# A change to a kernel

A Trainium2 kernel in raw Bass. Each change is traced through the code before it is run; then its result is given, and at the end why.

## The inputs

From the reference program:

~~~python
D_MODEL = 1024
BATCH = 1
SEQ = 512
DEPTH = 2
GRID_W = 64
CTX_LEN = 256
EPS = 1e-6
ADA_SCALE = 0.5
HEAD_DIM = 128
BLOCK = 128
A_Q_HEADS = 8
A_KV_HEADS = 2
A_REP = A_Q_HEADS // A_KV_HEADS
WINDOW = 128
B_Q_HEADS = 8
B_KV_HEADS = 2
B_REP = B_Q_HEADS // B_KV_HEADS
ROPE_THETA = 10000.0
A_Q = A_Q_HEADS * HEAD_DIM
A_KV = A_KV_HEADS * HEAD_DIM
B_Q = B_Q_HEADS * HEAD_DIM
B_KV = B_KV_HEADS * HEAD_DIM
ATTN_SPLITS = [A_Q, A_KV, A_KV, A_Q, B_Q, B_KV, B_KV, B_Q]
ATTN_IN = sum(ATTN_SPLITS)
ATTN_WIDTH = A_Q + B_Q
D_INNER = 2 * D_MODEL
SSM_HEAD_DIM = 64
SSM_HEADS = D_INNER // SSM_HEAD_DIM
SSM_GROUPS = 8
D_STATE = 128
D_CONV = 3
SSM_CHUNK = 128
CONV_DIM = D_INNER + 2 * SSM_GROUPS * D_STATE
SSM_SPLITS = [D_INNER, CONV_DIM, 2 * SSM_HEADS]
SSM_IN = sum(SSM_SPLITS)
kernel_name = "hybrid_ctx_prefix_attn_ssd_backbone"
_drawn_inputs = setup_inputs
def setup_inputs(seed: int = 0) -> dict:
    key = jax.random.key(seed)
    ks = jax.random.split(key, 24)
    na = (DEPTH + 1) // 2
    ns = DEPTH // 2
    nrm = lambda k, shape, scale: jax.random.normal(k, shape, jnp.float32) * scale
    dt0 = jnp.exp(jax.random.uniform(ks[16], (ns, 2, SSM_HEADS), jnp.float32, math.log(1e-3), math.log(1e-1)))
    return {
        "x": nrm(ks[0], (BATCH, SEQ, D_MODEL), 1.0),
        "c": nrm(ks[1], (BATCH, D_MODEL), 1.0),
        "ctx": nrm(ks[2], (BATCH, CTX_LEN, D_MODEL), 1.0),
        "c_ctx": nrm(ks[3], (D_MODEL,), 1.0),
        "w_ada": nrm(ks[4], (DEPTH, D_MODEL, 3 * D_MODEL), ADA_SCALE * D_MODEL ** -0.5),
        "b_ada": nrm(ks[5], (DEPTH, 3 * D_MODEL), 0.01),
        "norm_pre": 1.0 + nrm(ks[6], (DEPTH, D_MODEL), 0.05),
        "norm_post": 1.0 + nrm(ks[7], (DEPTH, D_MODEL), 0.05),
        "attn_w_in": nrm(ks[8], (na, D_MODEL, ATTN_IN), D_MODEL ** -0.5),
        "attn_w_out": nrm(ks[9], (na, ATTN_WIDTH, D_MODEL), ATTN_WIDTH ** -0.5),
        "attn_sink": nrm(ks[10], (na, A_Q_HEADS), 0.5),
        "attn_q_norm": 1.0 + nrm(ks[11], (na, HEAD_DIM), 0.05),
        "attn_k_norm": 1.0 + nrm(ks[12], (na, HEAD_DIM), 0.05),
        "ssm_w_in": nrm(ks[13], (ns, D_MODEL, SSM_IN), D_MODEL ** -0.5),
        "ssm_conv_w": nrm(ks[14], (ns, D_CONV, CONV_DIM), D_CONV ** -0.5),
        "ssm_conv_b": nrm(ks[15], (ns, CONV_DIM), 0.01),
        "ssm_dt_bias": dt0 + jnp.log(-jnp.expm1(-dt0)),
        "ssm_a_log": jnp.log(jax.random.uniform(ks[17], (ns, 2, SSM_HEADS), jnp.float32, 1.0, 16.0)),
        "ssm_d": 1.0 + nrm(ks[18], (ns, SSM_HEADS), 0.1),
        "ssm_norm": 1.0 + nrm(ks[19], (ns, D_INNER), 0.05),
        "ssm_w_out": nrm(ks[20], (ns, D_INNER, D_MODEL), D_INNER ** -0.5),
    }
def setup_inputs(seed=0):
    import zlib
    import numpy as np
    out = dict(_drawn_inputs(seed))
    spreads = {}
    factors = {'b_ada': 2.812,
     'norm_post': 2.793,
     'attn_sink': 8.0,
     'attn_q_norm': 8.0,
     'attn_k_norm': 8.0,
     'ssm_conv_b': 8.0,
     'ssm_d': 4.044,
     'ssm_norm': 4.054}
    for name, (base, spread) in spreads.items():
        noise = np.random.default_rng([zlib.crc32(name.encode()), seed]).standard_normal(out[name].shape)
        drawn = base * np.exp(spread * noise) if base else spread * noise
        out[name] = __import__('jax').numpy.asarray(drawn.astype(out[name].dtype))
    for name, factor in factors.items():
        out[name] = (out[name] * factor).astype(out[name].dtype)
    return out
~~~

## The kernel

This version passes the check below. Parts that the changes do not touch are left out, as marked.

~~~python
import concourse.bass as bass
from concourse import mybir
from contextlib import ExitStack
P = 128
D_MODEL, SEQ, CTX = 1024, 512, 256
TOK = CTX + SEQ
TT = TOK // P
CT = CTX // P
KT = D_MODEL // P
EPS = 1e-6
HEADS = 16
GROUPS = 4
# ... lines 13 to 17 left out
SSM_GROUPS = 8
SSM_HEADS = 32
GH = SSM_HEADS // SSM_GROUPS
HD = 64
GW = GH * HD
LT = SEQ // P
DIRS = 2
# ... lines 25 to 32 left out
R_LOG, R_EA, R_WE, R_DEC, R_D = 0, 4, 8, 13, 18
TAB_ROWS = 19
STEPS = 5
FWD, BWD = (0, 1, 2, 3, 4), (1, 0, 5, 4, 3)
ROWS = {"sink": (0, 8), "a_log": (8, 72), "dt_bias": (72, 136), "d": (136, 168)}
NROWS = 168
def build(nc, io):
    f32, f32r = mybir.dt.float32, mybir.dt.float32r
    ALU, ACT, AX = mybir.AluOpType, mybir.ActivationFunctionType, mybir.AxisListType
    PE_, V_, A_, G_ = nc.tensor, nc.vector, nc.scalar, nc.gpsimd
# ... lines 43 to 50 left out
    def f(ap):
        return ap.bitcast(f32)
# ... lines 53 to 140 left out
    for name, n in (("U", 3 * TOK + SEQ), ("sz", LT * GW), ("E", DIRS * GH * P), ("y1", 2 * GW), ("y2", GW),
                    ("y3", GW), ("yg", GW)):
# ... lines 143 to 146 left out
    with ExitStack() as s:
        rows1 = sbuf(s, "rows1", [P, NROWS - 8])
        TAB = sbuf(s, "TAB", [P, TAB_ROWS, 2 * SSM_HEADS])
        GP = sbuf(s, "GP", [P, TAB_ROWS, DIRS, GH])
# ... lines 151 to 155 left out
        gsel = sbuf(s, "gsel", [P, DIRS, GH], f32r)
# ... lines 157 to 163 left out
        xt = sbuf(s, "xt", [P, TT, GW])
        xthi = sbuf(s, "xthi", [P, LT, GW], f32r)
        xtlo = sbuf(s, "xtlo", [P, LT, GW], f32r)
# ... lines 167 to 170 left out
        xw = sbuf(s, "xw", [P, 2, DIRS * GW])
        xwhi = sbuf(s, "xwhi", [P, 2, DIRS * GW], f32r)
        xwlo = sbuf(s, "xwlo", [P, 2, DIRS * GW], f32r)
        hcur = sbuf(s, "hcur", [P, DIRS * GW])
        hdec = sbuf(s, "hdec", [P, DIRS * GW])
        Hhi = sbuf(s, "Hhi", [P, LT, DIRS, GW], f32r)
        Hlo = sbuf(s, "Hlo", [P, LT, DIRS, GW], f32r)
        Wm = sbuf(s, "Wm", [P, GH * P])
        Mf = sbuf(s, "Mf", [P, GH * P])
        Mhi = sbuf(s, "Mhi", [P, GH * P], f32r)
        Mlo = sbuf(s, "Mlo", [P, GH * P], f32r)
        xD = sbuf(s, "xD", [P, 2, GW])
        thz = sbuf(s, "thz", [P, LT * GW])
        CTH = sbuf(s, "CTH", [P, TOK])
        yss = sbuf(s, "yss", [P, 2])
        ynm = sbuf(s, "ynm", [P, GW])
# ... lines 187 to 204 left out
    s_weight_hi, s_weight_lo, s_weight_used = sem("weight_hi"), sem("weight_lo"), sem("weight_used")
# ... lines 206 to 251 left out
    W_DT = W_OUT0 + 2 * KT
    W_SSM = W_DT + 1
    W_OUT1 = W_SSM + 6 * SSM_GROUPS
    USES_SSM = [n + 2 * KT // NR for n in USES_OUT0]
    TRI_STEPS = 11
    Q_OUT1 = W_OUT1 - W_SSM
# ... lines 258 to 287 left out
    s_group_columns, s_group_rows = sem("group_columns"), sem("group_rows")
    s_sum_rows = sem("sum_rows")
    s_tokens_transposed, s_tokens_out, s_tokens_hi, s_tokens_lo = sem("tokens_transposed"), sem("tokens_out"), sem("tokens_hi"), sem("tokens_lo")
    s_bc_hi, s_bc_lo = sem("bc_hi"), sem("bc_lo")
    s_z_tanh, s_z_silu = sem("z_tanh"), sem("z_silu")
    s_x_weighted, s_x_weighted_hi, s_x_weighted_lo = sem("x_weighted"), sem("x_weighted_hi"), sem("x_weighted_lo")
    s_state_added, s_state_decayed, s_state_new, s_state_hi, s_state_lo = (sem("state_added"), sem("state_decayed"), sem("state_new"), sem("state_hi"),
                                    sem("state_lo"))
    s_log_decays, s_decays, s_decays_summed, s_cb_decayed, s_cb_decayed_hi, s_cb_decayed_lo = (sem("log_decays"), sem("decays"), sem("decays_summed"),
                                             sem("cb_decayed"), sem("cb_decayed_hi"), sem("cb_decayed_lo"))
    s_y_chunk, s_y_off_scaled, s_y_diag_d, s_y_off_sum, s_y_sum = sem("y_chunk"), sem("y_off_scaled"), sem("y_diag_d"), sem("y_off_sum"), sem("y_sum")
    s_x_d, s_y_gated1, s_y_squares, s_y_variance, s_y_rstd, s_y_normed = (sem("x_d"), sem("y_gated1"), sem("y_squares"), sem("y_variance"),
# ... lines 300 to 313 left out
    def bcast2(ap, n):
        return ap.unsqueeze(2).broadcast_to([P, n, 2])
    block = keep.enter_context(nc.Block())
    @block.sync
    def _(sp):
# ... lines 319 to 346 left out
        for g in range(GROUPS + 1):
# ... lines 348 to 353 left out
            for c in range(2):
                u = 2 * g + 2 + c
                if u < 2 * GROUPS + 2:
                    sp.wait_ge(s_weight_lo, u - 1)
# ... lines 358 to 360 left out
        def head_loads(j):
            for c in range(2):
                sp.wait_ge(s_weight_lo, W_HEAD0 + 2 * (j - 1) + c + 1)
# ... lines 364 to 382 left out
        for c in range(2):
            sp.wait_ge(s_weight_lo, W_OUT0 - 2 + c + 1)
# ... lines 385 to 392 left out
        for c in range(NR, 2 * KT):
# ... lines 394 to 397 left out
            sp.wait_ge(s_weight_lo, W_OUT0 + c - NR + 1)
            sp.dma_start(wraw[:, c % NR], io["w_out0"][c]).then_inc(s_raw_weights_loaded[c % NR], 16)
        sp.wait_ge(s_weight_lo, W_OUT0 + 2 * KT)
        sp.dma_start(wraw[:, NR - 1, :, 0:2 * SSM_HEADS], io["w_dt"]).then_inc(s_raw_weights_loaded[NR - 1], 16)
        def tile_load(q, q3):
            sp.wait_ge(s_weight_lo, W_SSM + q - 2 if not (isinstance(q, int) and q < 3) else W_OUT0 + 2 * KT - 3 + q)
# ... lines 404 to 407 left out
        for t in range(LT):
            sp.dma_start(io["x1_spill"][t], X1[:, CT + t, :]).then_inc(s_x1_stored, 16)
# ... lines 410 to 426 left out
        def out1_load(c):
            if c < NR - 1:
                sp.wait_ge(s_weight_lo, W_OUT1 - 2 + c)
            elif c == NR - 1:
                sp.wait_ge(s_weight_lo, W_DT + 1)
            else:
                sp.wait_ge(s_weight_lo, W_OUT1 + c - NR + 1)
# ... lines 434 to 446 left out
    def window(b, banded):
        if b < CT:
            lo = hi = 0
        elif banded:
            lo, hi = max(0, b - CT - 1), min(LT, b - CT + 2)
# ... lines 452 to 478 left out
    def _(act):
# ... lines 480 to 720 left out
        A_.activation(TAB[:, R_EA:R_EA + LT, :], cF[:, CT:TT, :], ACT.Exp)
        for i in range(STEPS):
            A_.activation(TAB[:, R_DEC + i, 0:SSM_HEADS], cT[:, FWD[i], 0:SSM_HEADS], ACT.Exp)
            last = A_.activation(TAB[:, R_DEC + i, SSM_HEADS:H2_], cT[:, BWD[i], SSM_HEADS:H2_], ACT.Exp)
# ... lines 725 to 751 left out
        def squares(g, c):
            act.wait_ge(s_y_gated1, LT * g + c + 1)
            A_.activation(y1[:, 0:GW], yg, ACT.Square, accum_out=yss[:, 0:1]).then_inc(s_y_squares, 1)
# ... lines 755 to 766 left out
        def decays(g, c):
# ... lines 768 to 770 left out
            for d in range(DIRS):
                for h in range(GH):
                    x = slice((d * GH + h) * P, (d * GH + h + 1) * P)
                    last = A_.activation(E[:, x], psT[:, x], ACT.Exp, bias=GP[:, R_LOG + c, d, h:h + 1])
            last.then_inc(s_decays, 1)
        def weighted_hi(g, i):
            act.wait_ge(s_x_weighted, STEPS * g + i + 1)
            A_.activation(xwhi[:, i % 2], xw[:, i % 2], ACT.Copy).then_inc(s_x_weighted_hi, 1)
# ... lines 779 to 783 left out
        def ssd(g, last):
            G = g + 1
            ps = psT[:, 0:TOK].rearrange("p (t d) -> p t d", t=TT)
            for i in range(3):
                act.wait_ge(s_tokens_transposed, 3 * g + i + 1)
                A_.activation(xt[:, :, i * P:(i + 1) * P] if i < 2 else bthi[:], ps, ACT.Copy).then_inc(s_tokens_out, 1)
            act.wait_ge(s_tokens_out, 3 * g + 2)
            A_.activation(xthi[:], xt[:, CT:TT, :], ACT.Copy).then_inc(s_tokens_hi, 1)
# ... lines 792 to 801 left out
            act.wait_ge(s_group_columns, g + 1)
            decays(g, 0)
            for i in range(STEPS):
                if i + 2 < STEPS:
                    act.wait_ge(s_state_added, STEPS * g + i + 1)
                    weighted_hi(g, i + 2)
                if i:
                    act.wait_ge(s_state_new, STEPS * g + i + 1)
                    A_.activation(Hhi[:, i - 1, 0, :], hcur[:, 0:GW], ACT.Copy)
                    A_.activation(Hhi[:, LT - i, 1, :], hcur[:, GW:2 * GW], ACT.Copy).then_inc(s_state_hi, 1)
# ... lines 812 to 892 left out
    def _(dve):
# ... lines 894 to 920 left out
        for k in range(KT):
# ... lines 922 to 924 left out
            V_.tensor_tensor(hlo[:, k, :], HS0[:, k % 2, :], f(hhi[:, k, :]), ALU.subtract).then_inc(s_h_lo, 1)
# ... lines 926 to 954 left out
        for g in range(GROUPS):
# ... lines 956 to 966 left out
            V_.tensor_tensor(Vlo[:, :, vals], psT[:, 0:TOK].rearrange("p (t d) -> p t d", t=TT),
                             f(Vhi[:, :, vals]), ALU.subtract).then_inc(s_v_lo, 1)
# ... lines 969 to 973 left out
            V_.tensor_tensor(Klo[:, g, :], QR[:], f(Khi[:, g, :]), ALU.subtract).then_inc(s_q_lo, 1)
# ... lines 975 to 982 left out
        def attention(r, last):
            for s in range(SLOTS + 3):
# ... lines 985 to 1022 left out
                if 1 <= s <= SLOTS:
# ... lines 1024 to 1027 left out
                    V_.tensor_tensor(PTlo[:, a // P:TT, q], psT[:, a:TOK].rearrange("p (t q) -> p t q", q=P),
                                     f(PThi[:, a // P:TT, q]), ALU.subtract).then_inc(s_probs_t_lo, 1)
# ... lines 1030 to 1060 left out
        for k in range(HEADS):
            dve.wait_ge(s_y_hi, k + 1)
            V_.tensor_tensor(Ylo[:, k, :], Yraw[:, k % 2, :], f(Yhi[:, k, :]), ALU.subtract).then_inc(s_y_lo, 1)
# ... lines 1064 to 1093 left out
        for t in range(TT):
            out_scaled(0, t, Yo, grow[:, int(t < CT), :])
# ... lines 1096 to 1104 left out
        for k in range(KT):
            dve.wait_ge(s_h_scaled, KT + k + 1)
            V_.tensor_copy(h1hi[:, k, :], HS1[:, k % 2, :]).then_inc(s_h_hi, 1)
            dve.wait_ge(s_h_hi, KT + k + 1)
            V_.tensor_tensor(h1lo[:, k, :], HS1[:, k % 2, :], f(h1hi[:, k, :]), ALU.subtract).then_inc(s_h_lo, 1)
        dve.wait_ge(s_h_lo, KT + KT)
        V_.tensor_scalar(convh[:], cols[:, COLS["conv_w"][0]:COLS["conv_b"][1]], 0.5, None, ALU.mult).then_inc(s_halved_columns, 1)
        V_.tensor_scalar(normh[:], col("ssm_norm", 0, 16), 0.5, None, ALU.mult).then_inc(s_halved_columns, 1)
        def group_taps(g):
            at = convh[:].rearrange("p (j b g) -> p j b g", j=4, b=4)
            V_.tensor_copy(gtap[:, :, 0:2], convh[:].rearrange("p (j b) -> p j b", j=4)[:, :, ds(2 * g, 2)])
            V_.tensor_copy(gtap[:, :, 2:4], at[:, :, 2:4, ds(g, 1)].rearrange("p j b g -> p j (b g)")).then_inc(s_halved_columns, 1)
        dve.wait_ge(s_halved_columns, 2)
        group_taps(0)
        H2_ = 2 * SSM_HEADS
        def outer_taps(g, i, u, ps, n, mid, step, done, k):
            dve.wait_ge(mid, k + 1)
            V_.scalar_tensor_tensor(u[:, 1:n], ps[:, 0:n - 1], tap(0, i), u[:, 1:n], ALU.mult, ALU.add).then_inc(step, 1)
            dve.wait_ge(step, k + 1)
            V_.scalar_tensor_tensor(u[:, 0:n - 1], ps[:, 1:n], tap(2, i), u[:, 0:n - 1], ALU.mult,
                                    ALU.add).then_inc(done, 1)
        def taps_ctx(g, i):
            outer_taps(g, i, U[i], psC, CTX, s_conv_mid_ctx, s_conv_ctx_step, s_conv_ctx, 3 * g + i)
        def taps_lat(g, i):
            outer_taps(g, i, lat(U[i], i), psL[i % 2], SEQ, s_conv_mid_lat, s_conv_lat_step, s_conv_lat, 4 * g + i)
        def silu(g, i):
            dve.wait_ge(s_conv_tanh, 4 * g + i + 1)
            V_.scalar_tensor_tensor(U[i], CTH[:, 0:SEQ if i == 3 else TOK], 1.0, U[i], ALU.add, ALU.mult).then_inc(s_conv_done, 1)
        def rows_b(ap):
            return ap.unsqueeze(1).broadcast_to([P, TT, H2_])
        dve.wait_ge(s_rows_loaded, 16)
        dve.wait_ge(s_x1_stored, 16 * LT)
        dve.wait_ge(s_dt_projected, 2)
        V_.tensor_tensor(dt_x, psT[:, 0:TT * H2_].rearrange("p (t h) -> p t h", t=TT), rows_b(rows1[:, H2_:2 * H2_]),
                         ALU.add).then_inc(s_dt_step, 1)
        dve.wait_ge(s_dt_step, 1)
        V_.scalar_tensor_tensor(dt_nx, dt_x, -1.0, dt_x, ALU.mult, ALU.min).then_inc(s_dt_step, 1)
        dve.wait_ge(s_dt_step, 3)
        V_.tensor_scalar(dt_u, dt_e, 1.0, None, ALU.add).then_inc(s_dt_step, 1)
        dve.wait_ge(s_dt_step, 5)
        V_.scalar_tensor_tensor(dt_e, dt_u, -1.0, dt_e, ALU.add, ALU.subtract).then_inc(s_dt_correction, 1)
        V_.reciprocal(dt_nx, dt_u).then_inc(s_dt_correction, 1)
        dve.wait_ge(s_dt_correction, 2)
        V_.tensor_tensor(dt_e, dt_e, dt_nx, ALU.mult).then_inc(s_dt_correction, 1)
        dve.wait_ge(s_dt_correction, 3)
        V_.tensor_tensor(dt_l, dt_l, dt_e, ALU.subtract).then_inc(s_dt_correction, 1)
        dve.wait_ge(s_dt_correction, 4)
        V_.scalar_tensor_tensor(dt_x, dt_x, 0.0, dt_l, ALU.max, ALU.add).then_inc(s_dt_correction, 1)
        dve.wait_ge(s_dt_correction, 5)
        dve.wait_ge(s_dt_step, 6)
        V_.tensor_scalar(dt_u, dt_x, 1e-37, None, ALU.max)
        V_.tensor_copy(TAB[:, R_D, 0:SSM_HEADS], rows1[:, 2 * H2_:2 * H2_ + SSM_HEADS])
        V_.memset(TAB[:, R_D, SSM_HEADS:H2_], 0.0)
        V_.scalar_tensor_tensor(dt_a, dt_x, -1.0, rows_b(rows1[:, 0:H2_]), ALU.mult, ALU.mult).then_inc(s_a_split, 1)
        dve.wait_ge(s_a_split, 2)
        V_.tensor_tensor(alo[:], dt_a, f(ahi[:]), ALU.subtract).then_inc(s_a_split, 1)
        taps_ctx(0, 0)
        dve.wait_ge(s_running_sums, 2)
        V_.tensor_tensor(dt_nx, psS[:, 0:TT * H2_].rearrange("p (t h) -> p t h", t=TT), acu[:],
                         ALU.subtract).then_inc(s_running_sums, 1)
        dve.wait_ge(s_dt_step, 7)
        V_.tensor_tensor(TAB[:, R_LOG:R_LOG + LT, :], dt_u[:, CT:TT, :], acu[:, CT:TT, :], ALU.subtract)
        dve.wait_ge(s_running_sums, 4)
        for i in range(STEPS):
            V_.tensor_tensor(TAB[:, R_WE + i, 0:SSM_HEADS], dt_l[:, FWD[i], 0:SSM_HEADS], dt_x[:, FWD[i], 0:SSM_HEADS],
                             ALU.mult)
            last = V_.tensor_tensor(TAB[:, R_WE + i, SSM_HEADS:H2_], dt_l[:, BWD[i], SSM_HEADS:H2_],
                                    dt_x[:, BWD[i], SSM_HEADS:H2_], ALU.mult)
        last.then_inc(s_running_sums, 1)
        for i in range(4):
            if 0 < i < 3:
                taps_ctx(0, i)
            taps_lat(0, i)
            silu(0, i)
            if i == 1:
                dve.wait_ge(s_sum_rows, 2)
                V_.tensor_tensor(cumT[H2_:2 * H2_, :], psT[0:H2_, 0:SEQ], f(cumT[0:H2_, :]), ALU.subtract).then_inc(s_sum_rows, 1)
        def variance1(g, c):
            dve.wait_ge(s_y_squares, LT * g + c + 1)
            V_.tensor_scalar(yvv[:, 0:1], yss[:, 0:1], 0.25 / GW, EPS, ALU.mult, ALU.add).then_inc(s_y_variance, 1)
        def by_head(ap, n):
            return ap.rearrange("p (h x) -> p h x", x=n)
# ... lines 1187 to 1192 stand in the diff
        def decay_sum(g, c):
            dve.wait_ge(s_decays, LT * g + c + 1)
            V_.tensor_tensor(Wm[:], E[:, 0:GH * P], E[:, GH * P:2 * GH * P], ALU.add).then_inc(s_decays_summed, 1)
        def cb_times(g, c):
            dve.wait_ge(s_decays_summed, LT * g + c + 1)
            dve.wait_ge(s_cb_done, LT * g + c + 1)
            V_.tensor_tensor(by_head(Mf[:], P), by_head(Wm[:], P),
                             ybank[1][:, 0:P].unsqueeze(1).broadcast_to([P, GH, P]), ALU.mult).then_inc(s_cb_decayed, 1)
# ... lines 1201 to 1206 stand in the diff
        def ssd(g, last):
            G = g + 1
            w = W_SSM + 6 + 6 * g
            dve.wait_ge(s_triangles, TRI_STEPS + 1)
            if not last:
# ... lines 1212 to 1223 stand in the diff
            if not last:
                ssm_weight_lo(w, 1, 0)
            dve.wait_ge(s_z_tanh, g + 1)
            V_.scalar_tensor_tensor(sz, thz[:], 1.0, psS[:, :], ALU.add, ALU.mult).then_inc(s_z_silu, 1)
            dve.wait_ge(s_group_columns, g + 1)
            for i in range(STEPS):
                if i:
                    dve.wait_ge(s_state_new, STEPS * g + i)
                    V_.tensor_tensor(by_head(hdec[:], HD), by_head(hcur[:], HD), per_head(GP[:, R_DEC + i], 0, DIRS, HD),
                                     ALU.mult).then_inc(s_state_decayed, 1)
                    dve.wait_ge(s_state_decayed, (STEPS - 1) * g + i)
                dve.wait_ge(s_state_added, STEPS * g + i + 1)
                if i == 0:
# ... lines 1237 to 1246 stand in the diff
                if i == 2:
                    if not last:
                        ssm_weight_lo(w + 1, 0, 1)
                    else:
                        for c in range(2):
                            ssm_weight_lo(W_OUT1 + c, (W_OUT1 + c) % 2, c)
                    cb_lo(g, 0)
                if i == 3 and not last:
                    taps_ctx(G, 0)
            if not last:
# ... lines 1257 to 1264 stand in the diff
                dve.wait_ge(s_x_d, n + 1)
                dve.wait_ge(s_y_chunk, n + 1)
                V_.tensor_tensor(y2, ybank[1][:, P:P + GW], xD[:, c % 2], ALU.add).then_inc(s_y_diag_d, 1)
                dve.wait_ge(s_y_off_done, n + 1)
                V_.tensor_tensor(by_head(y1, HD), by_head(ybank[0], HD), per_head(GP[:, R_EA + c], 0, DIRS, HD),
                                 ALU.mult).then_inc(s_y_off_scaled, 1)
                if c < LT - 1:
                    cb_times(g, c + 1)
                dve.wait_ge(s_y_off_scaled, n + 1)
                V_.tensor_tensor(y3, y1[:, 0:GW], y1[:, GW:2 * GW], ALU.add).then_inc(s_y_off_sum, 1)
                if c < LT - 1:
                    cb_lo(g, c + 1)
                dve.wait_ge(s_y_off_sum, n + 1)
                V_.tensor_tensor(y2, y2, y3, ALU.add).then_inc(s_y_sum, 1)
                dve.wait_ge(s_y_sum, n + 1)
                if c:
                    dve.wait_ge(s_y_normed, n)
# ... lines 1282 to 1287 stand in the diff
                if c == 1 and not last:
                    taps_lat(G, 1)
                    ssm_weight_lo(w + 3, 0, 0)
                if c == 2 and not last:
                    silu(G, 1)
                    taps_ctx(G, 2)
                if c == 3 and not last:
                    ssm_weight_lo(w + 4, 1, 1)
            if not last:
                taps_lat(G, 2)
                silu(G, 2)
                taps_lat(G, 3)
                silu(G, 3)
                ssm_weight_lo(w + 5, 0, 2)
        with dve.Fori(0, SSM_GROUPS - 1) as g:
            ssd(g, False)
        ssd(SSM_GROUPS - 1, True)
        for k in range(HEADS):
            dve.wait_ge(s_y_hi, HEADS + k + 1)
            V_.tensor_tensor(Y1lo[:, k, :], Y1raw[:, k % 2, :], f(Y1hi[:, k, :]), ALU.subtract).then_inc(s_y_lo, 1)
            if k == 7:
                for j in range(KT):
                    V_.tensor_scalar(dg1[:, j, :], ident[:], gcolx[:, 1, j, 0:1], None, ALU.mult).then_inc(s_gate1_diag, 1)
        out_first_half(1, Yo1)
        dve.wait_ge(s_gate1_rows_out, 1)
        dve.wait_ge(s_x1_reloaded, 16 * LT)
        out_variance(1, 0)
        for t in range(LT):
            out_scaled(1, t, Yo1, grow1[:])
            if t < LT - 1:
                out_variance(1, t + 1)
            out_added(1, t, X2, Yo1)
    @block.gpsimd
    def _(pool):
        G_.memset(half[:], -0.5).then_inc(s_y_stored, STORED)
        G_.memset(ones[:], 1.0).then_inc(s_constants_made, 1)
        G_.memset(ident[:], 0.0).then_inc(s_constants_made, 1)
        G_.memset(nothing[:], 0.0).then_inc(s_y1_stored, 16)
        pool.wait_ge(s_constants_made, 2)
        G_.affine_select(out=ident[:], in_=ident[:], compare_op=ALU.not_equal, fill=1.0, base=0,
                         pattern=[[-1, P]], channel_multiplier=1).then_inc(s_constants_made, 1)
        pool.wait_ge(s_constants_made, 3)
        G_.tensor_copy(identr[:], ident[:]).then_inc(s_constants_made, 1)
        def inv_sqrt(dst, src, n, done):
            G_.tensor_tensor(dst, src, half[:, 0:n], ALU.pow).then_inc(done, 1)
        def weight_lo(w, par, slot):
            pool.wait_ge(s_weight_hi, w + 1)
            G_.tensor_tensor(wlo[:, par], wraw[:, slot], f(whi[:, par]), ALU.subtract).then_inc(s_weight_lo, 1)
        def modulation(tile0, tile1):
            for n in range(2 * tile0, 2 * tile1):
                if n % 3 != 2:
                    continue
                j, (place, loaded, count) = n // 3, ada_slot(n // 2)
                pool.wait_ge(loaded, count)
                if j >= 2:
                    pool.wait_ge(s_modulation_product_summed, j - 1)
                G_.tensor_tensor(products[j % 2], place, csilu[:, n % 2, :], ALU.mult).then_inc(s_modulation_product, 1)
        pool.wait_ge(s_y_stored, STORED)
        pool.wait_ge(s_silu_c_step, 2)
        modulation(0, ADA_EARLY // 2 + 2)
        pool.wait_ge(s_variance, 1)
        inv_sqrt(rstd[:, 0, 0:TT], vvar[:, 0, 0:TT], TT, s_rstd)
        modulation(ADA_EARLY // 2 + 2, ADA_EARLY)
        weight_lo(0, 0, 0)
        weight_lo(1, 1, 1)
        pool.wait_ge(s_h_lo, KT)
        for m in range(2):
            sign = 1 - 2 * m
            G_.memset(T2[:, m * P:(m + 1) * P], 0.0).then_inc(s_band_masks, 1)
            pool.wait_ge(s_band_masks, 3 * m + 1)
            G_.affine_select(out=T2[:, m * P:(m + 1) * P], in_=T2[:, m * P:(m + 1) * P], compare_op=ALU.is_ge,
                             fill=MASKED, base=0, pattern=[[sign, P]], channel_multiplier=-sign).then_inc(s_band_masks, 1)
            pool.wait_ge(s_band_masks, 3 * m + 2)
            G_.tensor_copy(maskr[:, m, :], T2[:, m * P:(m + 1) * P]).then_inc(s_band_masks, 1)
        def qk_rstd(u, par):
            pool.wait_ge(s_qk_variance, u + 1)
            inv_sqrt(rq[:, par, :], vq[:], TT, s_qk_rstd)
        def q_lo(e, par):
            pool.wait_ge(s_q_hi, e + 1)
            G_.tensor_tensor(Qlo[:, par, :], QR[:], f(Qhi[:, par, :]), ALU.subtract).then_inc(s_q_lo, 1)
        modulation(ADA_EARLY, ADA_EARLY + LATE_AHEAD)
        for g in range(GROUPS):
            cut = ADA_EARLY + LATE_START[g] + LATE_SHARE[g][0]
            weight_lo(2 * g + 2, 0, 0)
            weight_lo(2 * g + 3, 1, 1)
            modulation(ADA_EARLY + LATE_START[g], cut)
            if g >= 2:
                qk_rstd(g - 2, g % 2)
            modulation(cut, ADA_EARLY + LATE_START[g + 1])
        q_lo(GROUPS, 0)
        for c in range(2):
            weight_lo(W_HEAD0 + 2 + c, c, c)
        def attention(r, last):
            for s in range(SLOTS + 3):
                n = SLOTS * r + s
                skip = lambda hs: hs is None or (last and hs == GROUPS - 1)
                if s < SLOTS and s % BLOCKS in (0, 2):
                    hs, v = s // BLOCKS, s % BLOCKS // 2
                    j = 2 * GROUPS * r + 2 * hs + v
                    if v == 0:
                        pool.wait_ge(s_raw_weights_loaded[2 + hs % 2], 16 * (USES_LAST[hs % 2] + hs // 2 + 1) + 16 * 2 * r)
                    pool.wait_ge(s_modulation_product_summed, POOL_LATE + j)
                    G_.tensor_tensor(product0[:], wraw[:, 2 + hs % 2].rearrange("p a b -> p (a b)"), csilu[:, v, :],
                                     ALU.mult).then_inc(s_modulation_product, 1)
                if not skip(hs := due(s, 4, 5)):
                    q_lo(GROUPS + GROUPS * r + hs + 1, (hs + 1) % 2)
                if not skip(hs := due(s, 5, 6)) and (hs + 1) % GROUPS >= 2:
                    qk_rstd(2 * r + hs + 1, (hs + 1) % 2)
                if not skip(hs := due(s, 4, 5)):
                    weight_lo(W_HEAD0 + 2 * (GROUPS * r + hs + 2), 0, 0)
                if not skip(hs := due(s, 7, 8)):
                    weight_lo(W_HEAD0 + 2 * (GROUPS * r + hs + 2) + 1, 1, 1)
        with pool.Fori(0, HEADS // GROUPS - 1) as r:
            attention(r, False)
        attention(HEADS // GROUPS - 1, True)
        for w in range(W_OUT0 + 2, W_OUT0 + 2 * KT):
            weight_lo(w, w % 2, (w - W_OUT0) % NR)
        def out_rstd(layer):
            for t in range(OUT_TILES[layer]):
                pool.wait_ge(s_variance, OUT_VAR[layer] + t + 2)
                inv_sqrt(rstd[:, 1 + 2 * layer, t:t + 1], vvar[:, 1 + 2 * layer, t:t + 1], 1, s_rstd)
        out_rstd(0)
        for b, (t0, t1) in enumerate(NORM_BATCHES):
            pool.wait_ge(s_variance, TT + 3 + b)
            inv_sqrt(rstd[:, 2, t0:t1], vvar[:, 2, t0:t1], t1 - t0, s_rstd)
        H2_ = 2 * SSM_HEADS
        pool.wait_ge(s_weight_hi, W_DT + 1)
        G_.tensor_tensor(wlo[:, 0, :, 0:H2_], wraw[:, NR - 1, :, 0:H2_], f(whi[:, 0, :, 0:H2_]),
                         ALU.subtract).then_inc(s_weight_lo, 1)
        weight_lo(W_SSM, 1, 0)
        pool.wait_ge(s_h_lo, KT + KT)
        G_.tensor_copy(onesr[:], ones[:]).then_inc(s_triangles, 1)
        tri = xt[:, 0, 0:P]
        n = 1
        for d in range(DIRS):
            sign = 1 - 2 * d
            for base, fill, dst in ((ones[:], 0.0, trir[:, d, :]), (None, MASKED, negr[:, d, :])):
                if base is None:
                    pool.wait_ge(s_triangles, n)
                    G_.memset(tri, 0.0).then_inc(s_triangles, 1)
                    n += 1
                    base = tri
                pool.wait_ge(s_triangles, n)
                G_.affine_select(out=tri, in_=base, compare_op=ALU.is_ge, fill=fill, base=0, pattern=[[sign, P]],
                                 channel_multiplier=-sign).then_inc(s_triangles, 1)
                pool.wait_ge(s_triangles, n + 1)
                G_.tensor_copy(dst, tri).then_inc(s_triangles, 1)
                n += 2
        G_.tensor_tensor(eye2[:], ident[:, 0:H2_], ident[:, H2_:2 * H2_], ALU.add).then_inc(s_triangles, 1)
        for q in range(1, 6):
            weight_lo(W_SSM + q, (W_SSM + q) % 2, q % 3)
        def by_head(ap, n):
            return ap.rearrange("p (h x) -> p h x", x=n)
# ... lines 1441 to 1480 stand in the diff
        for c in range(2, 2 * KT):
            weight_lo(W_OUT1 + c, (W_OUT1 + c) % 2, c % NR)
        out_rstd(1)
    @block.tensor
    def _(pe):
        def mm3(out, a_hi, a_lo, b_hi, b_lo, start, stop):
            PE_.matmul(out, a_hi, b_hi, start=start, stop=False, skip_group_check=True)
            PE_.matmul(out, a_hi, b_lo, start=False, stop=False, skip_group_check=True)
            return PE_.matmul(out, a_lo, b_hi, start=False, stop=stop, skip_group_check=True)
        pe.wait_ge(s_constants_made, 4)
        pe.wait_ge(s_x_normed, TT)
        for k in range(KT):
            ps = (psS, psT)[k % 2]
            if k >= 2:
                pe.wait_ge(s_h_scaled, k - 1)
            for t in range(TT):
                last = PE_.transpose(ps[:, t * P:(t + 1) * P], X0[:, t, k * P:(k + 1) * P], ident[:])
            last.then_inc(s_x_transposed, 1)
        def project(e, kind, part, k0, k1, w, done):
            par = kind
            toks = slice(0, CTX) if part == 0 else slice(CTX, TOK)
            out = psC[:, 0:CTX] if part == 0 else psL[kind][:, :]
            for i in range(k0, k1):
                k, m = divmod(i, 3)
                if m == 0 and kind == 0 and part == 0 and isinstance(e, int) and e == 0:
                    pe.wait_ge(s_h_lo, k + 1)
                a = (whi, whi, wlo)[m][:, par, k, :]
                b = (hhi, hlo, hhi)[m][:, k, toks]
                last = PE_.matmul(out, a, b, start=i == 0, stop=i == 3 * KT - 1, skip_group_check=True)
                if i == 3 * KT - 1:
                    last.then_inc(done, 1)
        def ctx_bank_free(e, kind):
            if kind == 0:
                if isinstance(e, int) and e <= GROUPS:
                    if e:
                        pe.wait_ge(s_tanh_ctx, e)
                else:
                    pe.wait_ge(s_gate_ctx, e - GROUPS)
            else:
                pe.wait_ge(s_q_ctx_evacuated, e + 1)
        def lat_bank_free(e, kind):
            if kind == 0:
                if not (isinstance(e, int) and e == 0):
                    pe.wait_ge(s_q_lat_evacuated, e)
            elif isinstance(e, int) and e <= GROUPS:
                if e:
                    pe.wait_ge(s_tanh_lat, e)
            else:
                pe.wait_ge(s_gate_lat, e - GROUPS)
        def tile_ready(w):
            pe.wait_ge(s_weight_hi, w + 1)
            pe.wait_ge(s_weight_lo, w + 1)
        def project_tile(e, kind, w):
            tile_ready(w)
            ctx_bank_free(e, kind)
            project(e, kind, 0, 0, 3 * KT, w, (s_q_ctx_proj, s_g_ctx_proj)[kind])
            lat_bank_free(e, kind)
            project(e, kind, 1, 0, 3 * KT, w, (s_q_lat_proj, s_g_lat_proj)[kind])
        def square_sums(u, e, pairs=None):
            pe.wait_ge(s_q_lat_evacuated, e + 1)
            if not (isinstance(u, int) and u == 0):
                pe.wait_ge(s_qk_variance, u)
            if pairs is not None:
                pe.wait_ge(s_y_gated, pairs)
            for t in range(TT):
                last = PE_.matmul(psV[:, t:t + 1], SQ[:, t * P:(t + 1) * P], ones[:, 0:1],
                                  start=True, stop=True, skip_group_check=True)
            last.then_inc(s_qk_square_sums, 1)
        def finish_kv(g):
            if g >= 2:
                square_sums(g - 2, g)
            pe.wait_ge(s_tanh_lat, g + 1)
            if g >= 1:
                pe.wait_ge(s_v_lo, g)
            if g >= 3:
                pe.wait_ge(s_k_normed, g - 2)
            for t in range(TT):
                last = PE_.transpose(psT[:, t * P:(t + 1) * P], TH[:, t * P:(t + 1) * P], ident[:])
            last.then_inc(s_v_transposed, 1)
            if g >= 2:
# ... lines 1561 to 1571 left out
        def scores(r, s):
# ... lines 1573 to 1581 left out
            if hi > lo:
                keys = slice(CTX + lo * P, CTX + hi * P)
                i = b - CT
# ... lines 1585 to 1601 left out
        def values(r, pair):
# ... lines 1603 to 1609 left out
            todo = [(c, SEQ // P + c, 0, 2) for c in range(CT)]
            if q:
# ... lines 1612 to 1614 left out
                for kt in range(min(lo0, lo1), max(hi0, hi1)):
                    in0, in1 = lo0 <= kt < hi0, lo1 <= kt < hi1
                    if in0 and in1 and slot(kt, lo0, a0) == slot(kt, lo1, a1):
                        todo.append((CT + kt, slot(kt, lo0, a0), 0, 2))
                    else:
                        if in0:
                            todo.append((CT + kt, slot(kt, lo0, a0), 0, 1))
                        if in1:
                            todo.append((CT + kt, slot(kt, lo1, a1), 1, 2))
# ... lines 1624 to 1762 left out
        for i in range(4):
            for part in range(2):
                if i == 3 and part == 0:
                    continue
                tile_start(0, i, part, W_SSM + i, True)
                if i == 1 and part == 1:
                    pe.wait_ge(s_running_sums, 2)
                project1(0, i, part, 0, 3 * KT, (W_SSM + i) % 2)
                if i == 0 and part == 1:
                    running_sums()
                if i == 1 and part == 1:
                    pe.wait_ge(s_dt_step, 1)
                    for t in range(LT):
                        last = PE_.transpose(psT[0:H2_, t * P:(t + 1) * P], acu[:, CT + t, :], ident[:])
                    last.then_inc(s_sum_rows, 1)
        pe.wait_ge(s_sum_rows, 3)
        def ssd(g, last_group):
            G = g + 1
            def tokens(i):
                pe.wait_ge(s_conv_done, 4 * g + i + 1)
                if i:
                    pe.wait_ge(s_tokens_out, 3 * g + i)
# ... lines 1785 to 1787 left out
            def z(half, cs):
                for c in cs:
                    q = slice((CT + c) * P, (CT + c + 1) * P)
                    for kk in range(KT // 2):
# ... lines 1792 to 1795 left out
                        last = mm3(psS[:, c * GW:(c + 1) * GW], h1hi[:, k, q], h1lo[:, k, q], wh, wl,
                                   k == 0 and c % 2 == 0, k == KT - 1)
                return last
            def next_part(p):
# ... lines 1800 to 1802 left out
                if p % 2 == 0:
                    tile_start(G, i, part, W_SSM + 6 + 6 * g + i, False)
                project1(G, i, part, 12 * (p % 2), 12 * (p % 2) + 12, (1, 0, 1, 0)[i])
            def log_decays(c):
# ... lines 1807 to 1811 left out
                for d in range(DIRS):
                    bank = psT[:, d * 512:(d + 1) * 512]
                    PE_.matmul(bank, identr[:], negr[:, d, :].unsqueeze(1).broadcast_to([P, GH, P]), start=True,
                               stop=False, skip_group_check=True)
                    for h in range(GH):
                        last = PE_.matmul(bank[:, h * P:(h + 1) * P], gsel[:, d, h:h + 1].broadcast_to([P, P]),
# ... lines 1818 to 1823 left out
            tile_ready(W_SSM + 4 + 6 * g)
# ... lines 1825 to 1829 left out
            tile_ready(W_SSM + 5 + 6 * g)
# ... lines 1831 to 1836 left out
            for i in range(STEPS):
                pe.wait_ge(s_x_weighted_lo, STEPS * g + i + 1)
                if i:
                    pe.wait_ge(s_state_new, STEPS * g + i)
                for d, u in ((0, FWD[i]), (1, BWD[i])):
                    x = slice(d * GW, (d + 1) * GW)
# ... lines 1843 to 1848 left out
            next_part(STEPS)
            pe.wait_ge(s_tokens_lo, g + 1)
            for c in range(LT):
                n = LT * g + c
                pe.wait_ge(s_cb_decayed_lo, n + 1)
                for h in range(GH):
                    x, m = slice(h * HD, (h + 1) * HD), slice(h * P, (h + 1) * P)
                    last = mm3(ybank[1][:, P + h * HD:P + (h + 1) * HD], Mhi[:, m], Mlo[:, m], xthi[:, c, x],
                               xtlo[:, c, x], True, True)
                last.then_inc(s_y_chunk, 1)
                if c == 0:
                    pe.wait_ge(s_state_new, STEPS * (g + 1))
                    pe.wait_ge(s_state_lo, LT * (g + 1))
# ... lines 1862 to 1864 left out
                mm3(ybank[0], bfhi[:, 1, q], bflo[:, 1, q], Hhi[:, c].rearrange("p d x -> p (d x)"),
                    Hlo[:, c].rearrange("p d x -> p (d x)"), True, True).then_inc(s_y_off_done, 1)
                next_part(6 + 2 * c)
                if c < LT - 1:
                    pe.wait_ge(s_y_diag_d, n + 1)
# ... lines 1870 to 1982 left out
~~~

## The check

Each version is built for the chip and then run in the instruction-level simulator with its race detector on. The run must end, and the outputs must be finite and agree with the reference within bounds. A version can fail by a data race, a semaphore race, a deadlock, NaN or inf, wrong values, a read of memory that it has not written, or a refusal by the build. The simulator fills memory that was never written with NaN and refuses most reads of bytes that still belong to an earlier tile. The race detector takes semaphore waits and drains, with what follows from them, as order. Queue order serves between TensorE's matmuls and transposes, except in the row-tile case below; on another engine it does not order a compute instruction's write after an earlier compute instruction's read, whatever the distance. It also counts as data races, when nothing orders them, two engines on one PSUM bank and 32-partition quadrant, reads included; two matmuls from different row tiles of one tiling mode into one bank and quadrant; and two Pool instructions in which different Q7 cores both read or both write the same 16 partitions, the cores being counted from each operand's start partition. A wait on an engine's compute instruction covers its earlier compute instructions. Most reads of SBUF or PSUM bytes last written under another tensor's name are refused, padding included.

## Change 1, to the kernel above

~~~diff
--- before.py
+++ after.py
@@ -1187,6 +1187,7 @@
         def per_head(ap, d0, d1, n):
             return ap.rearrange("p d h -> p (d h)")[:, d0 * GH:d1 * GH].unsqueeze(2).broadcast_to([P, (d1 - d0) * GH, n])
         dve.wait_ge(s_running_sums, 5)
+        dve.wait_ge(s_weight_lo, W_SSM + 6)
         def weighted_lo(g, i):
             dve.wait_ge(s_x_weighted_hi, STEPS * g + i + 1)
             V_.tensor_tensor(xwlo[:, i % 2], xw[:, i % 2], f(xwhi[:, i % 2]), ALU.subtract).then_inc(s_x_weighted_lo, 1)
@@ -1201,6 +1202,25 @@
         def cb_lo(g, c):
             dve.wait_ge(s_cb_decayed_hi, LT * g + c + 1)
             V_.tensor_tensor(Mlo[:], Mf[:], f(Mhi[:]), ALU.subtract).then_inc(s_cb_decayed_lo, 1)
+        def heads(ap):
+            return ap.unsqueeze(2).broadcast_to([P, GH, HD])
+        def times_d(g, c):
+            if c >= 2:
+                dve.wait_ge(s_y_diag_d, LT * g + c - 1)
+            V_.tensor_tensor(by_head(xD[:, c % 2], HD), by_head(xt[:, CT + c, :], HD), heads(GP[:, R_D, 0, :]),
+                             ALU.mult).then_inc(s_x_d, 1)
+        def weighted(g, i):
+            if i >= 2:
+                dve.wait_ge(s_x_weighted_lo, STEPS * g + i - 1)
+            for d, u in ((0, FWD[i]), (1, BWD[i])):
+                done = V_.tensor_tensor(by_head(xw[:, i % 2, d * GW:(d + 1) * GW], HD), by_head(xt[:, u, :], HD),
+                                        heads(GP[:, R_WE + i, d, :]), ALU.mult)
+            done.then_inc(s_x_weighted, 1)
+        def state_lo(g, i):
+            dve.wait_ge(s_state_hi, LT * g + i)
+            V_.tensor_tensor(Hlo[:, i - 1, 0, :], hcur[:, 0:GW], f(Hhi[:, i - 1, 0, :]), ALU.subtract)
+            V_.tensor_tensor(Hlo[:, LT - i, 1, :], hcur[:, GW:2 * GW], f(Hhi[:, LT - i, 1, :]),
+                             ALU.subtract).then_inc(s_state_lo, 1)
         def ssm_weight_lo(w, par, slot):
             dve.wait_ge(s_weight_hi, w + 1)
             V_.tensor_tensor(wlo[:, par], wraw[:, slot], f(whi[:, par]), ALU.subtract).then_inc(s_weight_lo, 1)
@@ -1212,12 +1232,18 @@
                 group_taps(G)
             V_.tensor_copy(GP[:], TAB[:].rearrange("p r (d h) -> p r d h", d=DIRS)[:, :, :, ds(GH * g, GH)]).then_inc(s_group_columns, 1)
             V_.tensor_copy(gsel[:], eye2[:].rearrange("p (d h) -> p d h", d=DIRS)[:, :, ds(GH * g, GH)]).then_inc(s_group_rows, 1)
+            dve.wait_ge(s_group_columns, g + 1)
+            dve.wait_ge(s_tokens_out, 3 * g + 2)
+            weighted(g, 0)
+            weighted(g, 1)
             dve.wait_ge(s_tokens_hi, g + 1)
             V_.tensor_tensor(xtlo[:], xt[:, CT:TT, :], f(xthi[:]), ALU.subtract).then_inc(s_tokens_lo, 1)
             dve.wait_ge(s_tokens_out, 3 * g + 3)
             V_.tensor_tensor(btlo[:], psT[:, 0:TOK].rearrange("p (t d) -> p t d", t=TT), f(bthi[:]), ALU.subtract).then_inc(s_b_tokens_lo, 1)
             weighted_lo(g, 0)
             weighted_lo(g, 1)
+            weighted(g, 2)
+            weighted(g, 3)
             dve.wait_ge(s_bc_hi, g + 1)
             V_.tensor_tensor(bflo[:, 0, :], U[2][:, CTX:TOK], f(bfhi[:, 0, :]), ALU.subtract)
             V_.tensor_tensor(bflo[:, 1, :], U[3], f(bfhi[:, 1, :]), ALU.subtract).then_inc(s_bc_lo, 1)
@@ -1237,10 +1263,13 @@
                     V_.tensor_copy(hcur[:], ybank[0]).then_inc(s_state_new, 1)
                 else:
                     if i > 1:
+                        state_lo(g, i - 1)
                         dve.wait_ge(s_state_lo, LT * g + i - 1)
                     V_.tensor_tensor(hcur[:], hdec[:], ybank[0], ALU.add).then_inc(s_state_new, 1)
                 if i + 2 < STEPS:
                     weighted_lo(g, i + 2)
+                if i == 0:
+                    weighted(g, 4)
                 if i == 0:
                     decay_sum(g, 0)
                     cb_times(g, 0)
@@ -1257,8 +1286,10 @@
                 taps_lat(G, 0)
                 taps_ctx(G, 1)
                 ssm_weight_lo(w + 2, 1, 2)
+            state_lo(g, STEPS - 1)
             dve.wait_ge(s_y1_stored, 16 * g + 16)
             decay_sum(g, 1)
+            times_d(g, 0)
             V_.tensor_copy(gnorm[:], normh[:, ds(2 * g, 2)]).then_inc(s_group_norm_columns, 1)
             for c in range(LT):
                 n = LT * g + c
@@ -1282,6 +1313,8 @@
                 V_.tensor_tensor(yg, y2, sz[:, c * GW:(c + 1) * GW], ALU.mult).then_inc(s_y_gated1, 1)
                 if c < LT - 2:
                     decay_sum(g, c + 2)
+                if c < LT - 1:
+                    times_d(g, c + 1)
                 variance1(g, c)
                 if c == 0 and not last:
                     silu(G, 0)
@@ -1441,40 +1474,10 @@
         def per_head(ap, n):
             return ap.unsqueeze(2).broadcast_to([P, ap.shape[1], n])
         def ssd(g, last):
-            pool.wait_ge(s_group_columns, g + 1)
-            pool.wait_ge(s_tokens_out, 3 * g + 2)
-            weighted(g, 0)
-            weighted(g, 1)
-            weighted(g, 2)
-            weighted(g, 3)
-            weighted(g, 4)
-            for i in range(1, STEPS):
-                state_lo(g, i)
             for c in range(LT):
                 n = LT * g + c
-                if c == 0:
-                    times_d(g, 0)
-                if c < LT - 1:
-                    times_d(g, c + 1)
                 pool.wait_ge(s_y_variance, n + 1)
                 inv_sqrt(yrs[:, 0:1], yvv[:, 0:1], 1, s_y_rstd)
-        def times_d(g, c):
-            if c >= 2:
-                pool.wait_ge(s_y_diag_d, LT * g + c - 1)
-            G_.tensor_tensor(by_head(xD[:, c % 2], HD), by_head(xt[:, CT + c, :], HD), per_head(GP[:, R_D, 0, :], HD),
-                             ALU.mult).then_inc(s_x_d, 1)
-        def weighted(g, i):
-            if i >= 2:
-                pool.wait_ge(s_x_weighted_lo, STEPS * g + i - 1)
-            for d, u in ((0, FWD[i]), (1, BWD[i])):
-                done = G_.tensor_tensor(by_head(xw[:, i % 2, d * GW:(d + 1) * GW], HD), by_head(xt[:, u, :], HD),
-                                        per_head(GP[:, R_WE + i, d, :], HD), ALU.mult)
-            done.then_inc(s_x_weighted, 1)
-        def state_lo(g, i):
-            pool.wait_ge(s_state_hi, LT * g + i)
-            G_.tensor_tensor(Hlo[:, i - 1, 0, :], hcur[:, 0:GW], f(Hhi[:, i - 1, 0, :]), ALU.subtract)
-            G_.tensor_tensor(Hlo[:, LT - i, 1, :], hcur[:, GW:2 * GW], f(Hhi[:, LT - i, 1, :]),
-                             ALU.subtract).then_inc(s_state_lo, 1)
         with pool.Fori(0, SSM_GROUPS - 1) as g:
             ssd(g, False)
         ssd(SSM_GROUPS - 1, True)
~~~

### Trace

1. Hunks in order.
- H1: DVE gains `dve.wait_ge(s_weight_lo, W_SSM + 6)` before the group loop.
- H2: DVE gains `heads`, `times_d`, `weighted` and `state_lo` (buffers xD, xw, Hlo; reads of xt, GP, hcur, Hhi; semaphores s_x_d, s_x_weighted, s_state_lo).
- H3: in DVE `ssd`, waits on s_group_columns and s_tokens_out, then weighted 0 and 1; weighted 2 and 3 after `weighted_lo(g, 1)`.
- H4: `state_lo(g, i - 1)` for i = 2, 3, 4; `weighted(g, 4)` at i = 0.
- H5: `state_lo(g, 4)` and `times_d(g, 0)` after the step loop.
- H6: `times_d(g, c + 1)` for c = 0, 1, 2.
- H7: Pool loses those calls, their definitions and two waits; only yrs work remains.

2. H1. Weights 0 to W_SSM+5 make W_SSM+6 increments, the last five of them from Pool's `for q in range(1, 6)`. DVE's own first increment in the loop, `ssm_weight_lo(w, 1, 0)` with w = W_SSM+6, now follows all of Pool's. Before the change, that order came through Pool's weighted(0, 0), which followed those weights on Pool's queue; the new wait replaces it. Could it hang? Pool needs s_weight_hi up to W_SSM+6. The tiles that those weights displace are projected in the prologue, and their taps and silu are issued on DVE above the wait. The position of the ACT rounding of W_SSM+4 and +5 is not printed; formerly weighted(0, 0) stood behind it too, so only the GP, gsel, xtlo and btlo work newly stands behind it. Nothing printed makes that rounding depend on those four.

3. The other s_weight_lo handover: DVE does W_OUT1+0 and +1 at i == 2 of the last group, Pool continues with c = 2. Pool first passes `s_y_variance` 32, incremented by a later DVE instruction, which covers both DVE increments. Ordered.

4. Operands of `weighted`. xw[:, i%2, 256 columns] viewed as [P,4,64]; xt[:, u, :] as [P,4,64]; GP[:, R_WE+i, d, :] is [P,4], broadcast to [P,4,64]. R_WE+4 = 12 lies below R_DEC 13. All are SBUF fp32, and both inputs start at partition 0, so the quadrant hang that the Trainium skill's VectorE page describes does not arise. GP is DVE's own earlier output; the same page warns that same-engine read-after-write needs a semaphore, and `dve.wait_ge(s_group_columns, g + 1)` supplies it. xt is written by ACT for i = 0, 1, and `s_tokens_out` 3g+2 covers both.

5. xw reuse, g = 0. weighted 0 and 1 bring s_x_weighted to 2. ACT rounds each; weighted_lo 0 and 1 wait for s_x_weighted_hi 1 and 2 and bring s_x_weighted_lo to 2. weighted 2 waits for lo >= 1, weighted 3 for lo >= 2. So slot 0's DVE reader is complete, and its ACT reader was waited for inside weighted_lo. At i = 0, weighted_lo(2) makes lo 3, and weighted 4 waits for 3. Total 5 per group, which agrees with `STEPS * g + i + 1`.

6. Do weighted(g+1, 0) and (g+1, 1), which have no slot wait, overwrite under weighted_lo(g, 4) or (g, 3)? Queue order alone does not serve on DVE. But `dve.wait_ge(s_y_off_scaled, n + 1)` in the chunk loop waits on a later DVE instruction, covering both reads; the ACT reads were waited for by weighted_lo. Middle trip g = 3: weighted(3, 0) makes 16, and ACT waits for 16.

7. xwhi and xwlo. `weighted_hi(g+1, 0)` writes xwhi[:, 0], last read by PE at step 4. It waits for weighted(g+1, 0), issued after DVE passed `s_state_added` 5g+5, so PE is finished. xwlo follows from the same DVE wait.

8. Step loop as a deadlock question, g = 0. DVE i = 0 waits for state_added 1; PE's step 0 needs lo 1, present. weighted_lo(2) needs ACT's weighted_hi(2), which needs state_added 1 and s_x_weighted 3, both present. weighted 4 gives 5. i = 1: state_added 2; weighted_lo(3) needs hi 4, given at ACT i = 1 after state_added 2. i = 2: state_added 3, then state_lo(1) waits for s_state_hi 1; ACT i = 1 gives it after state_new 2, already issued. weighted_lo(4) needs ACT i = 2, which needs s_x_weighted 5, present. i = 4: state_lo(3) needs state_hi 3, after state_new 4. All are met. DVE previously waited for s_state_lo at the same places, with s_state_hi behind it, so the dependencies inside the loop are no wider.

9. state_lo data. At i = 2 hcur holds step 1's state, and ACT's Hhi[:, 0, 0] and Hhi[:, 3, 1] come from it. The read of hcur follows state_new through ACT's s_state_hi. The following hcur write is held by `dve.wait_ge(s_state_lo, LT * g + i - 1)`: at i = 2 that is 1, exactly state_lo(1)'s increment. The first subtract has no increment, but the second one's covers it.

10. state_lo(g, 4) after the loop: needs state_hi 4g+4 from ACT i = 4 after state_new 5g+5. It stands behind taps_lat(G, 0), taps_ctx(G, 1) and ssm_weight_lo(w+2). Could PE need state_lo before supplying those? PE waits for `s_state_lo, LT * (g + 1)` only at c == 0, after `next_part(STEPS)`. Six half parts, if taken in the prologue's order, complete tile 0's two parts and tile 1's ctx part. The part table and the ACT order for the third tile's rounding are left out, so that much rests on lines not printed. Nothing printed closes a cycle.

11. Hlo and hcur across groups. state_lo(G, 1) overwrites Hlo read by PE for group g; DVE passed `s_y_off_done` 4g+4. hcur's copy at i = 0 follows state_lo(g, 4) through the chunk loop's DVE waits, and ACT's last hcur read through s_state_hi 4g+4.

12. times_d. times_d(g, 0) is issued before `dve.wait_ge(s_x_d, n + 1)` at c = 0; times_d(g, c+1) comes at the tail of trip c. Counts 4g+1 to 4g+4 match. times_d(g, 2), at trip 1, waits for s_y_diag_d 4g+1, the reader of xD slot 0 at c = 0; times_d(g, 3) waits for 4g+2. Slots of the previous group are covered by s_y_off_scaled waits. GP row 18 and xt are already waited for.

13. Next group's overwrites. GP: the last DVE reader is y_off_scaled(g, 3), which is waited for; times_d(g, 3) is covered by s_x_d 4g+4; ACT's bias reads by s_decays. xt: ACT rewrites it after its squares(g, 3), which waits for s_y_gated1 4g+4, a DVE instruction after times_d(g, 3). The printed `squares` wait closes that, given ACT takes the groups in turn.

14. Pool's lost waits. yrs is rewritten at s_y_variance n+1. That follows ACT's squares and, for c > 0, `s_y_normed` n; for c = 0, `s_y1_stored` 16g+16 stands in DVE's path. The yrs reader is not printed, but those waits follow y_normed. yvv is protected the same way. Pool's loss of s_group_columns and s_tokens_out removes only guards of removed reads.

15. First use of xw, xD and Hlo is now on DVE. If their bytes belonged to earlier tensors, DVE has by then waited for x1_stored, triangles and Pool's weights; the allocation is left out. Added instructions touch no PSUM, so no new bank pair arises.

16. Weighing. Every moved call has its counts, its read-after-write wait and its slot wait. The riskiest new access is weighted 2 to 4 rewriting xw two steps later on the engine that also reads it; `dve.wait_ge(s_x_weighted_lo, STEPS * g + i - 1)` closes it. The remaining doubt is a cycle through unprinted ACT order around state_lo(g, 4) or the new weight wait. The forecast is a pass.

Verdict before the run: it passes the check (chance of passing: 86 in 100).

### Result

The version passed the check. It also gave the right result on a Trainium2 chip.

## Why change 1 passed

A near version failed with a semaphore race:

~~~text
SemaphoreRace: DVE (I-3565) increments semaphore 113:weight_lo from 63 to 64 and is not ordered after SP (I-364)'s wait for it >= 63, which can be met by Pool (I-4434) (incremented it to 63) and also by this update: on hardware the wait may pass after either.
~~~

From that version to this one:

~~~diff
--- before.py
+++ after.py
@@ -1188,4 +1188,5 @@
             return ap.rearrange("p d h -> p (d h)")[:, d0 * GH:d1 * GH].unsqueeze(2).broadcast_to([P, (d1 - d0) * GH, n])
         dve.wait_ge(s_running_sums, 5)
+        dve.wait_ge(s_weight_lo, W_SSM + 6)
         def weighted_lo(g, i):
             dve.wait_ge(s_x_weighted_hi, STEPS * g + i + 1)
~~~

The easiest break was the shared counter `s_weight_lo`. Pool raises it through `weight_lo`, its last five before the groups in `for q in range(1, 6)`, and DVE then raises it through `ssm_weight_lo`.

In the original kernel Pool's `weighted(0, 0)` was issued after those five. DVE reached `ssm_weight_lo(w, 1, 0)` only after `weighted_lo(g, 0)`, so waits through ACT ordered Pool's increments first. Moving `weighted` to DVE removed that chain, and `s_weight_hi` did not replace it.

The near version lacked only `dve.wait_ge(s_weight_lo, W_SSM + 6)`. Its message shows a DVE increment from 63 to 64 not ordered after SP's wait for 63, which Pool or that DVE increment could meet. The DVE increment is likely the one in `ssm_weight_lo(w, 1, 0)`, and the SP wait likely the one in `tile_load`; the message does not name the lines. The rule is the check's: where every increment is 1, as on `s_weight_lo`, an increment that a wait did not count must be ordered after the wait or after the increments that the wait counted. The new wait puts every Pool increment up to W_SSM + 6 before DVE's first; Pool's later ones, for W_OUT1 + 2 onward, come after DVE's last.

The moved data accesses keep their own waits, such as `dve.wait_ge(s_x_weighted_lo, STEPS * g + i - 1)` for xw and `dve.wait_ge(s_state_lo, LT * g + i - 1)` for hcur.

The trace in hindsight. The forecast was right. Step 2 decided it: it saw that the new wait stands in for the order once carried by Pool's weighted(0, 0). It spoke of order and hang rather than of a wait with two possible increments, and step 16 ranked xw reuse as riskiest instead.

One detail of step 2 is false: the GP, gsel, xtlo and btlo work is not all that newly stands behind the wait, since `group_taps(G)` of the first group does too. That did no harm. The counts of steps 2, 5, 8 and 12 agree with the code.

Steps 2 and 10 left a possible cycle in unprinted ACT and PE lines; the completed run settles that no deadlock occurs. Step 13 assumed ACT's group order, step 14 an unseen yrs reader and step 15 an unseen allocation; the check found no fault there. The chip's right result was observed separately.

To carry over. When work moves off an engine that shares a semaphore with its new engine, check whether the removed instructions also carried the order between the two engines' increments, and that a wait from which that order follows replaces it, such as an explicit wait for the first engine's count up to that point.
